# One transformer layer: two gated feed-forwards around two sparse attentions

A Trainium2 kernel in raw Bass, and a series of changes to it. Each change is traced through the code, then its result is given.

The weights form one numbered sequence of units, which the sync engine loads into six `raw` slots. For each unit the scalar engine writes a high part to `whi` and the vector engine the remainder to `wlo`, four slots each, and the tensor engine multiplies high by high, high by low and low by high into PSUM. Feed-forward pairs, down projections, the attention projections with their attention steps, and the up and output projections follow in that order. Counting semaphores order the engines: `w_hi` and `w_lo` count split units, `unit_done` counts finished ones, and `n_lo`, `gate_scaled`, `h_lo` and others count activations. Long stretches run as hardware loops whose waits grow with the trip.

## The inputs

The reference program's inputs, by name, type and shape:

~~~text
x_prompt: float32 [1, 256, 1024]
x_sample: float32 [8, 4, 1024]
cache_k_a: float32 [1, 20, 128, 1, 64]
cache_v_a: float32 [1, 20, 128, 1, 64]
cache_kidx_a: float32 [1, 20, 128, 64]
cache_k_b: float32 [1, 20, 128, 2, 64]
cache_v_b: float32 [1, 20, 128, 2, 64]
page_table: int32 [8, 2]
ffn1_norm: float32 [1, 1024]
ffn1_w_in: float32 [1, 1024, 5504]
ffn1_w_out: float32 [1, 2752, 1024]
mix_norm: float32 [1, 1024]
w_in: float32 [1, 1024, 4040]
q_norm_a: float32 [1, 64]
k_norm_a: float32 [1, 64]
q_norm_b: float32 [1, 64]
k_norm_b: float32 [1, 64]
gate_bias: float32 [1, 2048]
w_up_a: float32 [1, 512, 1024]
w_up_b: float32 [1, 512, 1024]
w_out: float32 [1, 1024, 1024]
ffn2_norm: float32 [1, 1024]
ffn2_w_in: float32 [1, 1024, 5504]
ffn2_w_out: float32 [1, 2752, 1024]
~~~

## The kernel

This version passes the check below. Parts that the changes do not touch are left out, as marked.

~~~python
from contextlib import ExitStack
import numpy as np
import concourse.bass as bass
from concourse import mybir
F32 = mybir.dt.float32
F32R = mybir.dt.float32r
BF16 = mybir.dt.bfloat16
I32 = mybir.dt.int32
ALU = mybir.AluOpType
ACT = mybir.ActivationFunctionType
AX = mybir.AxisListType.X
P = 128
EPS = 1e-6
ROPE_THETA = 10000.0
NEG = -float(2.0 ** 100)
TAKEN = -3.0e38
TAKEN_LIMIT = -2.0e38
NP_TOK, N_SEQ, N_NEW = 256, 8, 4
NS_TOK = N_SEQ * N_NEW
N = NP_TOK + NS_TOK
PAST = 256
PAGE = 128
NPG = PAST // PAGE
HD = 64
HEADS = 8
TOPK_PROMPT = NP_TOK // 4
TOPK_SAMPLE = (PAST + N_NEW) // 4
NK_S = PAST + NS_TOK
D = 1024
KB = D // P
DFF = 2752
FB = -(-DFF // P)
FTAIL = DFF - (FB - 1) * P
NR, NU = 6, 4
AHEAD = NU
C_ID, C_SWAP, C_BLK, C_ONE = 0, P, 2 * P, 3 * P
C_COS, C_SIN = 4 * P, 4 * P + N
C_CAUSAL = C_SIN + N
C_MASKS = C_CAUSAL + 2 * P
C_EXP = C_MASKS + NK_S
C_EXPT = C_EXP + 2 * P
C_HSEL = C_EXPT + 2 * NS_TOK
C_ALL = C_HSEL + HEADS
def shape_constants():
# ... lines 45 to 47 left out
    pos = np.concatenate([np.arange(NP_TOK), np.tile(PAST + np.arange(N_NEW), N_SEQ)]).astype(np.float32)
    ang = (pos[None, :] * inv[:, None]).astype(np.float32)
    c[:, C_COS:C_COS + N] = np.tile(np.cos(ang), (4, 1))
    c[:, C_SIN:C_SIN + N] = np.tile(np.concatenate([-np.sin(ang), np.sin(ang)]), (2, 1))
# ... lines 52 to 101 left out
    def project(*cols):
        units.append((KB, sum(w for w, _ in cols), [(0, P, 0, KB, sum(w for w, _ in cols[:i]), w, "w_in", 0, at)
                                                    for i, (w, at) in enumerate(cols)]))
# ... lines 105 to 126 left out
def packed_weights(weights):
    units, _ = weight_plan()
    out = np.zeros((len(units), P, KB, P), np.float32)
    for v, (_, _, pieces) in enumerate(units):
        for p0, np_, k0, nk, c0, w, name, r0, s0 in pieces:
            piece = weights[name][r0:r0 + nk * np_, s0:s0 + w].reshape(nk, np_, w)
            out[v, p0:p0 + np_, k0:k0 + nk, c0:c0 + w] = piece.transpose(1, 0, 2)
    return out
U_QI, U_KA, U_KI, U_KB, U_VB, U_VW, U_QB, U_QA, U_GATE, U_END = 0, 4, 5, 6, 7, 8, 9, 13, 17, 33
NORMED = [U_KA, U_KB] + list(range(U_QB, U_QA + 4))
LAST_QUERY = {U_KB: 0, U_QB + 3: 1, U_QA + 3: 2}
ROTATED = [u for u in range(U_GATE) if u not in (U_VB, U_VW)]
GAIN_OF = {U_KA: 41, U_KB: 43} | {u: 42 for u in range(U_QB, U_QB + 4)} | {u: 40 for u in range(U_QA, U_QA + 4)}
GAIN_ROWS = 44
T_VB, T_VA, T_WI, T_ALL = 0, 2 * HD, 3 * HD, 3 * HD + HEADS
X_PARTS = ((0, 2), (2, 4), (4, KB))
WARM = 16
Y_PARTS = ((0, 4), (4, 6), (6, 7), (7, KB))
IDX, MOBA, DSA = 0, 1, 2
N_STEPS = 24
STEPS_OF_SLOT = {12 + i: [2 * i, 2 * i + 1] for i in range(4)} | {17 + 2 * i: [8 + 2 * i, 9 + 2 * i] for i in range(8)}
TOK_SLOT, SCORE_SLOT = 11, 16
ROT_DELAY = 3
SEARCH_SLOT, SEARCH_STEPS = 20, 3
def step_kind(m):
    kind, a = divmod(m, 8)
    return (kind, 1, a) if a < 4 else (kind, 0, a - 4) if a < 6 else (kind, 2, a - 6)
def step_heads(form, i):
    return (i % 2, [i - i % 2, i - i % 2 + 1], 2 * P) if form == 1 else (i, [0, 1, 2, 3], P)
def out_group(m):
    kind, form, i = step_kind(m)
    g = (kind - 1) * 3 + {1: 0, 0: 1, 2: 2}[form]
    return g, i == {1: 3, 0: 1, 2: 1}[form]
def build(nc, a, o):
    units, first = weight_plan()
    ctx = ExitStack()
    with ctx:
        sems = {}
        def sem(name):
            sems[name] = ctx.enter_context(nc.semaphore(name))
            return sems[name]
        here = [-(-nc.sbuf_base // 128) * 128]
        def sb(name, shape, dt=F32, at=None):
            size = int(np.prod(shape[1:])) * (2 if dt == BF16 else 4)
            where = here[0] if at is None else at
            t = nc.alloc_sbuf_tensor_at(name, shape, dt, offset=where)
            if at is None:
                here[0] += -(-size // 32) * 32
            return t, where
        def new(name, shape, dt=F32):
            return sb(name, shape, dt)[0]
# ... lines 178 to 238 left out
        ps = [ctx.enter_context(nc.psum_tensor(f"ps{i}", [P, 512], F32)) for i in range(8)]
        zloc = ([qi[:, i, :] for i in range(4)] + [kv[:, i, :] for i in range(5)]
                + [qb[:, i, :] for i in range(4)] + [qa[:, i, :] for i in range(4)])
        KT_OF = {IDX: 0, MOBA: 1, DSA: 2}
        Q_OF = {IDX: qi, MOBA: qb, DSA: qa}
        K_OF = {IDX: kv[:, 1, :], MOBA: kv[:, 2, :], DSA: kv[:, 0, :]}
# ... lines 245 to 269 left out
        LOOP_UNITS, LOOP_PAIRS = 12, 6
        G_LOOPS = FB // 2 // 3
        G_HEAD = 2
        D_LOOPS = D // P // 4
        FIRST_HALF = KB // 2
        PAGE_DMAS = 16 * 7 * N_SEQ * NPG
        MS_AFTER = (2, 1)
        SQUARES = (KB // 2, KB // 2 + 1, KB // 2 + 2)
        MS_BANK = (7, 0, 7)
        BANKS_FREE = 3
        DOWN_FREE = 3
        UP_A_BANK = (0, 1, 4, 5)
        UP_B_BANK = (7, 6, 2, 3)
        def landed(v):
            return 16 * (v // NR + 1)
        LANDED_A_TURN = 16 * (LOOP_UNITS // NR)
        def x_part(k):
            return next(i for i, (a_, b_) in enumerate(X_PARTS) if a_ <= k < b_)
        def index_among(u, those):
            return those.index(u)
        def sample_columns(ap, kind, s):
            order = "p (b s m t) -> p s m b t" if kind == MOBA else "p (b m s t) -> p s m b t"
            return ap.rearrange(order, b=N_SEQ, m=4, s=2, t=N_NEW)[:, s]
        def z_bank(u):
            return (6, 7, 1, 2)[u] if u < 4 else 6 + u % 2
        def last_of_bank(u):
            return u - 2 if u >= 6 else u - 4
        def out_views(t, bank, kind, form):
            if form < 2:
                return [(t[:, :, form * P:(form + 1) * P], bank[:, :].rearrange("p (m q) -> p m q", m=4))]
            halves = [slice(s * HD, (s + 1) * HD) for s in range(2)]
            return [(t[h, :, NP_TOK:N].rearrange("p m (b t) -> p m b t", t=N_NEW),
                     sample_columns(bank[h, 0:2 * P], kind, s)) for s, h in enumerate(halves)]
        block = ctx.enter_context(nc.Block())
        @block.sync
        def _(sp):
            def load_x(i):
                k0, k1 = X_PARTS[i]
                sp.dma_start(x[:, k0:k1, :], a["x"][:, k0:k1, :]).then_inc(x_in[i], 16)
            def load(v, it=None):
                at = 0 if it is None else LOOP_UNITS * it
                if v >= NR:
# ... lines 312 to 315 left out
                if v == 0:
                    half = slice(0, FIRST_HALF)
                    sp.dma_start(raw[:, 0, half, :], src[:, half, :]).then_inc(first_in, 16)
                    load_x(0)
                    load_x(1)
                    sp.dma_start(raw[:, 1, half, :], a["weights"][1][:, half, :]).then_inc(second_in, 16)
                    half = slice(FIRST_HALF, KB)
                    sp.dma_start(raw[:, 0, half, :], src[:, half, :]).then_inc(raw_in[0], 16)
                    load_x(2)
                elif v == 1:
                    half = slice(FIRST_HALF, KB)
                    sp.dma_start(raw[:, 1, half, :], src[:, half, :]).then_inc(raw_in[1], 16)
                else:
                    sp.dma_start(raw[:, v % NR, 0:nk, :], src[:, 0:nk, :]).then_inc(raw_in[v % NR], 16)
            for f in (1, 2):
                g0, d0 = first[f"G{f}"], first[f"D{f}"]
# ... lines 332 to 349 left out
        def _(pool):
            pool_ops = [0]
            def squares(r, ready, base):
                n = pool_ops[0]
                for k in range(KB + 1):
                    if k < KB:
# ... lines 356 to 358 left out
                        dst = sq_block[k % 2] if k else ssq
                        nc.gpsimd.tensor_tensor(dst, x[:, k, :], x[:, k, :], ALU.mult).then_inc(pool_chain, 1)
                    if k >= 2:
                        pool.wait_ge(pool_chain, n + 2 * k - 2)
                        ins = nc.gpsimd.tensor_tensor(ssq, ssq, sq_block[(k - 1) % 2], ALU.add)
                        ins.then_inc(*((pool_chain, 1) if k < KB else (squares_ready, 1)))
                pool_ops[0] += 2 * KB - 2
            for k in range(0, KB, 2):
                pool.wait_ge(x_squared, k + 2)
                nc.gpsimd.tensor_tensor(sq[:, k, :], sq[:, k, :], sq[:, k + 1, :], ALU.add).then_inc(squares_ready, 1)
            nc.gpsimd.dma_start(ptab[:], a["page_table"].rearrange("a b -> (a b)")[None, :]).then_inc(ptab_in, 16)
            pool.wait_ge(ptab_in, 16)
            n_pool = a["cache_v_a"].shape[0]
# ... lines 372 to 381 left out
            def sample_queries(kind):
                if kind == IDX:
                    nc.gpsimd.memset(qz[:], 0.0).then_inc(qz_zero, 1)
                    pool.wait_ge(qz_zero, 1)
                for s in range(2):
                    half = slice(s * HD, (s + 1) * HD)
                    dst = sample_columns(qz[half, kind, :], kind, s)
                    src = Q_OF[kind][half, :, NP_TOK:N].rearrange("p m (b t) -> p m b t", t=N_NEW)
                    nc.gpsimd.tensor_copy(dst, src).then_inc(qz_ready, 1)
                    pool.wait_ge(qz_ready, 2 * kind + s + 1)
            def weigh(m):
                kind, form, i = step_kind(m)
                nh, w = {1: (2, 2 * P), 0: (4, P), 2: (1, NK_S)}[form]
                pool.wait_ge(rinv_ready, m - 7)
                pool.wait_ge(soft_done, m + 1)
                pv = probs[:, m % 2, 0:nh * w].rearrange("p (h k) -> p h k", h=nh)
                r = rinv[:, 4 * m:4 * m + nh].unsqueeze(2).to_broadcast([P, nh, w])
                nc.gpsimd.tensor_tensor(pv, pv, r, ALU.mult).then_inc(probs_ready, 1)
# ... lines 400 to 428 left out
            squares(2, o_evac, 0)
        @block.scalar
        def _(act):
            act.dma_start(gains[:], a["gain_cols"]).then_inc(gains_in, 16)
            def split_hi(v, it=0):
                nk, w, _ = units[v]
                act.wait_ge(raw_in[v % NR], landed(v) + LANDED_A_TURN * it)
                if v >= NU:
                    act.wait_ge(unit_done, v - NU + 1 + LOOP_UNITS * it)
                nc.scalar.activation(whi[:, v % NU, 0:nk, 0:w], raw[:, v % NR, 0:nk, 0:w], ACT.Copy)\
                    .then_inc(w_hi, 1)
            def first_split_hi(v, half):
                act.wait_ge(raw_in[v] if half else (first_in, second_in)[v], 16)
                ks = slice(half * FIRST_HALF, (half + 1) * FIRST_HALF)
                nc.scalar.activation(whi[:, v, ks, :], raw[:, v, ks, :], ACT.Copy).then_inc(w_hi if half else first_hi, 1)
            def square(k):
                nc.scalar.activation(sq[:, k, :], x[:, k, :], ACT.Square).then_inc(x_squared, 1)
            preloads = [0]
            act.wait_ge(masks_ready, 1)
            def preload(function):
                c = 5 + preloads[0]
                preloads[0] += 1
                nc.scalar.activation(eps_col[:, c:c + 1], eps_col[:, 0:1], function)
            def root(r):
                act.wait_ge(ms_done, r + 1)
                nc.scalar.activation(rms, ps[MS_BANK[r]][:, 0:N], ACT.Sqrt, bias=eps_col[:, 0:1]).then_inc(root_ready, 1)
            def norm_hi(r, k, it=0):
                if r == 0:
                    act.wait_ge(x_in[x_part(k)], 16)
                elif r == 1:
                    act.wait_ge(down_evac, DOWN_FREE + k + 1 + 4 * it)
                else:
                    act.wait_ge(o_evac, k + 1)
                at = slice(k, k + 1) if isinstance(it, int) else bass.ds(4 * it + k, 1)
                g = slice(KB * r + k, KB * r + k + 1) if isinstance(it, int) else bass.ds(4 * it + KB * r + k, 1)
                nc.scalar.activation(nhi[:, at, :], x[:, at, :], ACT.Copy, scale=gains[:, g]).then_inc(n_hi, 1)
            preload(ACT.Copy)
            first_split_hi(0, 0)
            act.wait_ge(gains_in, 16)
            for k in range(KB):
                norm_hi(0, k)
                if k == FIRST_HALF - 1:
                    first_split_hi(1, 0)
                    first_split_hi(0, 1)
            act.dma_start(cst[:], a["constants"]).then_inc(consts_in, 16)
            first_split_hi(1, 1)
            for v in (2, 3):
                split_hi(v)
                for k in range(4 * (v - 2), 4 * (v - 1)):
                    square(k)
            def pair(f, p, it=0):
                v = first[f"G{f}"] + 2 * p + 1
                gp = (f - 1) * FB + p
                w = P if p < FB - 1 else FTAIL
                if p == 0:
                    preload(ACT.Sqrt)
                    split_hi(v - 1 + AHEAD)
                    split_hi(v + AHEAD)
                    root(0 if f == 1 else 2)
                    preload(ACT.Silu)
                    split_hi(v + 1 + AHEAD)
                if p == FB - 2:
                    split_hi(v - 1 + AHEAD)
                    split_hi(v + AHEAD)
                act.wait_ge(gate_scaled, gp + 1 + LOOP_PAIRS * it)
                nc.scalar.activation(act_tmp[0:w, p % 2, 0, :], act_tmp[0:w, p % 2, 0, :], ACT.Silu).then_inc(silu_done, 1)
                if p not in (0, FB - 2):
                    if p > 1:
                        split_hi(v - 1 + AHEAD, it)
                    if p < FB - 1:
                        split_hi(v + AHEAD, it)
                act.wait_ge(prod_ready, gp + 1 + LOOP_PAIRS * it)
                at = slice(p, p + 1) if isinstance(it, int) else bass.ds(LOOP_PAIRS * it + p, 1)
                nc.scalar.activation(hhi[0:w, at, :], tmp[0:w, p % 2, :, :], ACT.Copy).then_inc(h_hi, 1)
            def gate_up(f):
                for p in range(G_HEAD):
                    pair(f, p)
                with act.Fori(0, G_LOOPS) as it:
                    for p in range(G_HEAD, G_HEAD + LOOP_PAIRS):
                        pair(f, p, it)
                for p in range(G_HEAD + G_LOOPS * LOOP_PAIRS, FB):
                    pair(f, p)
            def down_turn(it):
                v0 = first["D1"]
                for j in range(LOOP_UNITS):
                    if j % 6 >= 4:
                        norm_hi(1, 2 * (j // 6) + j % 6 - 4, it)
                    split_hi(v0 + j + AHEAD, it)
            gate_up(1)
            with act.Fori(0, D_LOOPS) as it:
                down_turn(it)
            vp = first["P"]
            def evict(m):
                n = m - 8
                act.wait_ge(probsT_done, n + 1)
                if n >= 2:
                    act.wait_ge(pv_done, n - 1)
                if step_kind(m)[1] == 2:
                    nc.scalar.activation(probsT[:, n % 2, 0:256], ps[2 + n % 2][:, 0:256], ACT.Copy)
                    nc.scalar.activation(probsT[0:NS_TOK, n % 2, 256:384], ps[2 + n % 2][0:NS_TOK, 256:384],
                                         ACT.Copy).then_inc(probsT_ready, 1)
                else:
                    nc.scalar.activation(probsT[:, n % 2, :], ps[2 + n % 2][:, :], ACT.Copy).then_inc(probsT_ready, 1)
            def attend(m):
# ... lines 533 to 545 left out
                else:
                    act.wait_ge(max_done, m - 7)
                    for h in range(nh):
                        ins = nc.scalar.activation(probs[:, m % 2, h * w:(h + 1) * w], ps[m % 2][:, h * w:(h + 1) * w],
                                                   ACT.Exp, bias=nmax[:, 4 * m + h:4 * m + h + 1],
                                                   accum_out=rsum[:, 4 * m + h:4 * m + h + 1])
                    ins.then_inc(soft_done, 1)
            def outputs_hi(m):
                if m >= 8 and out_group(m)[1]:
                    g = out_group(m)[0]
                    kind, form, _ = step_kind(m)
                    act.wait_ge(pv_done, m - 8 + 1)
                    dst_t = bhi if kind == MOBA else ahi
                    for dst, src in out_views(dst_t, ps[5 - g % 2], kind, form):
                        ins = nc.scalar.activation(dst, src, ACT.Copy)
                    ins.then_inc(out_hi, 1)
            for u in range(U_END):
                last_root = u - 1 == NORMED[-1]
# ... lines 564 to 583 left out
                if u - 1 in NORMED:
                    i = index_among(u - 1, NORMED)
                    act.wait_ge(zms_done, i + 1)
                    if i >= 2:
                        act.wait_ge(zn_ready, i - 1)
                    nc.scalar.activation(roots[:, i % 2, :], ps[5][:, 0:N], ACT.Sqrt, bias=eps_col[:, 0:1]).then_inc(zroot_ready, 1)
                    if i == len(NORMED) - 1:
                        preload(ACT.Exp)
# ... lines 592 to 607 left out
            def gate(j):
                for b in (j, 8 + j):
                    act.wait_ge(z_ready, U_GATE + b + 1)
                    nc.scalar.activation(gates[:, b, :], gates[:, b, :], ACT.Sigmoid,
                                         bias=gains[:, 24 + b:25 + b]).then_inc(sig_ready, 1)
# ... lines 613 to 634 left out
        def _(dve):
            chained = [0]
            def link(ins):
                chained[0] += 1
                ins.then_inc(dve_chain, 1)
                dve.wait_ge(dve_chain, chained[0])
            def split_lo(v, it=0):
                nk, w, _ = units[v]
                dve.wait_ge(w_hi, v + 1 + LOOP_UNITS * it)
                nc.vector.tensor_tensor(wlo[:, v % NU, 0:nk, 0:w], raw[:, v % NR, 0:nk, 0:w],
                                        whi[:, v % NU, 0:nk, 0:w].bitcast(F32), ALU.subtract).then_inc(w_lo, 1)
            def first_split_lo(v, half):
                if half:
                    dve.wait_ge(w_hi, v + 1)
                else:
                    dve.wait_ge(first_hi, v + 1)
                ks = slice(half * FIRST_HALF, (half + 1) * FIRST_HALF)
                nc.vector.tensor_tensor(wlo[:, v, ks, :], raw[:, v, ks, :], whi[:, v, ks, :].bitcast(F32),
                                        ALU.subtract).then_inc(w_lo if half else first_lo, 1)
# ... lines 654 to 658 left out
            for c in (40, 42):
                nc.vector.tensor_scalar(gains[:, c:c + 1], gains[:, c:c + 1], HD ** -0.5, None, ALU.mult).then_inc(scaled_gains, 1)
            def norm_lo(r, k, it=0):
                dve.wait_ge(n_hi, KB * r + k + 1 + 4 * it)
                at = slice(k, k + 1) if isinstance(it, int) else bass.ds(4 * it + k, 1)
                g = slice(KB * r + k, KB * r + k + 1) if isinstance(it, int) else bass.ds(4 * it + KB * r + k, 1)
                nc.vector.scalar_tensor_tensor(nlo[:, at, :], x[:, at, :], gains[:, g], nhi[:, at, :].bitcast(F32),
                                               ALU.mult, ALU.subtract).then_inc(n_lo, 1)
            def inverse_rms(r):
                dve.wait_ge(root_ready, r + 1)
                link(nc.vector.reciprocal(rstd[:], rms))
            first_split_lo(0, 0)
            for k in range(KB):
                norm_lo(0, k)
                if k == FIRST_HALF - 1:
                    first_split_lo(1, 0)
                    first_split_lo(0, 1)
            first_split_lo(1, 1)
            for v in (2, 3):
                split_lo(v)
            dve.wait_ge(consts_in, 16)
            nc.vector.tensor_copy(idb[:], c_(C_ID, P)).then_inc(masks_ready, 1)
            nc.vector.tensor_copy(causalb[:], c_(C_CAUSAL, 2 * P)).then_inc(masks_ready, 1)
            def pair(f, p, it=0):
                v = first[f"G{f}"] + 2 * p + 1
                gp = (f - 1) * FB + p
                bank, up_bank, w, up = ps[2 * (p % 3)], ps[2 * (p % 3) + 1], P, slice(0, P)
                if p == FB - 1:
                    up_bank, w, up = bank, FTAIL, slice(FTAIL, 2 * FTAIL)
                if p == 0:
                    split_lo(v - 1 + AHEAD)
                    split_lo(v + AHEAD)
                    inverse_rms(0 if f == 1 else 2)
                    split_lo(v + 1 + AHEAD)
                if p == FB - 2:
                    split_lo(v - 1 + AHEAD)
                    split_lo(v + AHEAD)
                dve.wait_ge(unit_done, v + 1 + LOOP_UNITS * it if p < FB - 2 else first[f"D{f}"])
                nc.vector.tensor_tensor(act_tmp[0:w, p % 2, 0, :], bank[0:w, 0:N], rstd[0:w, :],
                                        ALU.mult).then_inc(gate_scaled, 1)
                if gp >= 2:
                    dve.wait_ge(h_lo, gp - 1 + LOOP_PAIRS * it)
                nc.vector.tensor_tensor(tmp[0:w, p % 2, 0, :], up_bank[up, 0:N], rstd[up, :],
                                        ALU.mult).then_inc(pair_free, 1)
                if p not in (0, 1, FB - 2):
                    split_lo(v - 1 + AHEAD, it)
                dve.wait_ge(silu_done, gp + 1 + LOOP_PAIRS * it)
                dve.wait_ge(pair_free, gp + 1 + BANKS_FREE + LOOP_PAIRS * it)
                nc.vector.tensor_tensor(tmp[0:w, p % 2, 0, :], act_tmp[0:w, p % 2, 0, :], tmp[0:w, p % 2, 0, :],
                                        ALU.mult).then_inc(prod_ready, 1)
                if p not in (0, FB - 2, FB - 1):
                    split_lo(v + AHEAD, it)
                dve.wait_ge(h_hi, gp + 1 + LOOP_PAIRS * it)
                at = slice(p, p + 1) if isinstance(it, int) else bass.ds(LOOP_PAIRS * it + p, 1)
                dst = hlo[:, at, :] if p < FB - 1 else hhi[FTAIL:2 * FTAIL, at, :]
                nc.vector.tensor_tensor(dst, tmp[0:w, p % 2, :, :], hhi[0:w, at, :].bitcast(F32),
                                        ALU.subtract).then_inc(h_lo, 1)
            def gate_up(f):
                for p in range(G_HEAD):
                    pair(f, p)
                with dve.Fori(0, G_LOOPS) as it:
                    for p in range(G_HEAD, G_HEAD + LOOP_PAIRS):
                        pair(f, p, it)
                for p in range(G_HEAD + G_LOOPS * LOOP_PAIRS, FB):
                    pair(f, p)
# ... lines 724 to 749 left out
            def search_step(c):
                for work, rounds, final, mask, last_count in searches:
                    r = work.shape[0]
                    if 0 <= c < rounds:
                        link(nc.vector.max(best[0:r, :], work[:]))
                        if c == rounds - 1 and last_count:
                            link(nc.vector.memset(best[0:r, last_count:8], TAKEN))
                        link(nc.vector.match_replace(work[:], best[0:r, :], work[:], TAKEN))
                    if c == rounds:
                        link(nc.vector.tensor_scalar(work[:], work[:], TAKEN_LIMIT, NEG, ALU.is_gt, ALU.mult))
                        nc.vector.tensor_tensor(final[:], work[:], mask, ALU.add).then_inc(sel_ready, 1)
                    c -= rounds + 1
            def attend(m):
                if 8 <= m < N_STEPS:
                    kind, form, i = step_kind(m)
                    nh, w = {1: (2, 2 * P), 0: (4, P), 2: (1, NK_S)}[form]
                    dve.wait_ge(logits_done, m + 1)
                    nc.vector.tensor_reduce(nmax[:, 4 * m:4 * m + nh], ps[m % 2][:, 0:nh * w].rearrange("p (h k) -> p h k", h=nh),
                                            AX, ALU.max, negate=True).then_inc(max_done, 1)
                if m == 8:
                    dve.wait_ge(score_ps, 2)
                    nc.vector.tensor_tensor(acc_s[:], ps[3][0:NS_TOK, 0:NK_S], c_(C_MASKS, NK_S, NS_TOK), ALU.add)\
                        .then_inc(score_ready, 1)
                    dve.wait_ge(score_ready, 1)
            def attend_late(m):
                if m < 6:
# ... lines 776 to 780 left out
                    for j, b in enumerate(blocks):
# ... lines 782 to 785 left out
                        if j == len(blocks) - 1:
                            ins.then_inc(idx_acc, 1)
                            dve.wait_ge(idx_acc, m + 1)
                        else:
# ... lines 790 to 794 left out
            def outputs_lo(m):
                if m >= 8 and out_group(m)[1]:
                    g = out_group(m)[0]
                    kind, form, _ = step_kind(m)
                    dve.wait_ge(out_hi, g + 1)
                    lo_t, hi_t = (blo, bhi) if kind == MOBA else (alo, ahi)
                    for (dst, src), (hi, _) in zip(out_views(lo_t, ps[5 - g % 2], kind, form),
                                                   out_views(hi_t, ps[5 - g % 2], kind, form)):
                        ins = nc.vector.tensor_tensor(dst, src, hi.bitcast(F32), ALU.subtract)
                    ins.then_inc(out_lo, 1)
            for u in range(U_END):
                for m in STEPS_OF_SLOT.get(u, []):
# ... lines 807 to 814 left out
                if u == 0:
                    split_lo(vp + AHEAD)
                    inverse_rms(1)
                dve.wait_ge(unit_done, vp + u + 1)
                bank = ps[z_bank(u)]
                if u < U_GATE:
                    w = units[vp + u][1]
                    nc.vector.tensor_tensor(zloc[u][0:w], bank[0:w, 0:N], rstd[0:w, :], ALU.mult).then_inc(z_ready, 1)
                else:
                    nc.vector.tensor_tensor(gates[:, u - U_GATE, :], bank[:, 0:N], rstd[:], ALU.mult).then_inc(z_ready, 1)
                if u:
                    split_lo(vp + u + AHEAD)
# ... lines 827 to 854 left out
            def merged_lo(j):
                dve.wait_ge(m_hi, j + 1)
                nc.vector.tensor_tensor(mlo[:, j, :], tmp[:, j % 2, 0, :], mhi[:, j, :].bitcast(F32), ALU.subtract).then_inc(m_lo, 1)
            def gate_b(j):
                dve.wait_ge(sig_ready, 2 * j + 2)
                dve.wait_ge(up_b_done, j + 1)
                nc.vector.tensor_tensor(gates[:, 8 + j, :], gates[:, 8 + j, :], ps[UP_B_BANK[j % 4]][:, 0:N],
                                        ALU.mult).then_inc(b_gated, 1)
# ... lines 863 to 894 left out
        def _(pe):
            def unit(v, out, xs, it=0, kl=None, start=True, stop=True, x_sem=None, x_base=0, done=None):
                nk, w, _ = units[v]
                if v < 2:
                    pe.wait_ge(first_lo, v + 1)
                else:
                    pe.wait_ge(w_lo, v + 1 + LOOP_UNITS * it)
                ks = range(nk) if kl is None else kl
                for i, k in enumerate(ks):
                    if v < 2 and k == FIRST_HALF:
                        pe.wait_ge(w_lo, v + 1)
                    if x_sem:
                        pe.wait_ge(x_sem, x_base + k + 1)
                    hi, lo, r = xs(k)
                    h, l = whi[0:r, v % NU, k, 0:w], wlo[0:r, v % NU, k, 0:w]
                    nc.tensor.matmul(out[0:w, 0:N], h, hi, start=start and i == 0, stop=False)
                    nc.tensor.matmul(out[0:w, 0:N], h, lo, start=False, stop=False)
                    ins = nc.tensor.matmul(out[0:w, 0:N], l, hi, start=False, stop=stop and done is not False and i == len(ks) - 1)
                if done is not False:
                    ins.then_inc(unit_done if done is None else done, 1)
            def tail_block(v, out):
                last = units[v][0] - 1
                nc.tensor.matmul(out[:, 0:N], whi[:, v % NU, last, :], hhi[:, FB - 1, :], start=False, stop=False)
                nc.tensor.matmul(out[:, 0:N], wlo[:, v % NU, last, :], hhi[:, FB - 1, :],
                                 start=False, stop=True).then_inc(unit_done, 1)
            ident = c_(C_ID, P)
            pe.wait_ge(warm_ready, 1)
            for _ in range(WARM):
                nc.tensor.matmul(ps[MS_BANK[0]][:, :], warm[:, 0:P], warm[:], start=True, stop=True)
            def mean_square(r):
                if r == 0:
                    pe.wait_ge(consts_in, 16)
                pe.wait_ge(squares_ready, SQUARES[r])
                sums = [sq[:, k, :] for k in range(0, KB, 2)] if r == 0 else [ssq]
                for i, s in enumerate(sums):
                    ins = nc.tensor.matmul(ps[MS_BANK[r]][:, 0:N], c_(C_ONE, P), s, start=i == 0, stop=i == len(sums) - 1)
                ins.then_inc(ms_done, 1)
            normed = lambda k: (nhi[:, k, :], nlo[:, k, :], P)
            def two_units(v, outs, cut, x_base, between=None):
                for g in range(2):
                    unit(v + g, outs[g], normed, kl=range(cut), done=False, x_sem=n_lo, x_base=x_base)
                if between is not None:
                    mean_square(between)
                for g in range(2):
                    unit(v + g, outs[g], normed, kl=range(cut, KB), start=False, x_sem=n_lo, x_base=x_base)
            def pair(f, p, it=0, r=None):
                v = first[f"G{f}"] + 2 * p
                pe.wait_ge(pair_free, (f - 1) * FB + p + 1 + LOOP_PAIRS * it)
                if r == 0:
                    two_units(v, ps[0:2], FIRST_HALF, 0)
                    return
                for g in range(2):
                    if r is not None and g == 0:
                        unit(v + g, ps[2 * (p % 3) + g], normed, it, x_sem=n_lo, x_base=KB * r)
                    else:
                        unit(v + g, ps[2 * (p % 3) + g], normed, it)
                    if p < G_HEAD and 2 * p + g == MS_AFTER[f - 1]:
                        mean_square((0, 2)[f - 1])
            def gate_up(f, r):
                for p in range(G_HEAD):
                    pair(f, p, r=r if p == 0 else None)
                with pe.Fori(0, G_LOOPS) as it:
                    for p in range(G_HEAD, G_HEAD + LOOP_PAIRS):
                        pair(f, p, it)
                v = first[f"G{f}"] + 2 * (FB - 2)
                for i, (p, g) in enumerate(((FB - 2, 0), (FB - 1, 0), (FB - 2, 1))):
                    if g == 0:
                        pe.wait_ge(pair_free, (f - 1) * FB + p + 1)
                    unit(v + i, ps[2 * (p % 3) + g], normed)
            def down_turn(f, it, q0=0):
                v = first[f"D{f}"] + 6 * q0
                for q in range(2):
                    pe.wait_ge(down_evac, KB * (f - 1) + 2 * (q0 + q) + DOWN_FREE - 2 + 4 * it)
                    for t in range(3):
                        pe.wait_ge(h_lo, (f - 1) * FB + min(FB, KB * (t + 1)))
                        for m in range(2):
                            hidden = lambda k, t=t: (hhi[:, KB * t + k, :], hlo[:, KB * t + k, :], P)
                            unit(v + 6 * q + 2 * t + m, ps[(6, 4)[q] + m], hidden, it, start=t == 0, stop=t == 2,
                                 kl=range(KB if t < 2 else FB - 1 - 2 * KB), done=None if t < 2 else False)
                            if t == 2:
                                tail_block(v + 6 * q + 2 * t + m, ps[(6, 4)[q] + m])
# ... lines 976 to 978 left out
            def logits(m):
# ... lines 980 to 985 left out
                if i == 0 and form == 1:
                    pe.wait_ge(z_final, index_among({IDX: U_KI, MOBA: U_QB + 3, DSA: U_QA + 3}[kind], ROTATED) + 1)
                if form == 2:
                    pe.wait_ge(qz_ready, 2 * (kind + 1))
# ... lines 990 to 1007 left out
                else:
# ... lines 1009 to 1016 left out
                    for j, b in enumerate(blocks):
                        for half in range(2):
# ... lines 1019 to 1023 left out
                            if j == nh - 1:
                                ins.then_inc(logits_done, 1)
            def sample_scores():
                pe.wait_ge(wexp_ready, 2)
                for g in range(2):
                    pe.wait_ge(soft_done, 6 + g + 1)
                    nc.tensor.matmul(ps[3][0:NS_TOK, 0:NK_S], wexp[:, g, :], probs[:, g, 0:NK_S],
                                     start=g == 0, stop=g == 1).then_inc(score_ps, 1)
            def probs_T(m):
# ... lines 1033 to 1045 left out
                else:
                    for j in range(4):
                        ins = nc.tensor.transpose(bank[:, j * P:(j + 1) * P], pr[:, j * P:(j + 1) * P], ident)
                ins.then_inc(probsT_done, 1)
            def outputs(m):
                n = m - 8
                kind, form, i = step_kind(m)
                g, _ = out_group(m)
                bank = ps[5 - g % 2]
                pe.wait_ge(probsT_ready, n + 2)
                if i == 0 and g >= 2:
# ... lines 1057 to 1061 left out
                if form == 2:
                    if kind == DSA:
                        pe.wait_ge(va2_ready, 2)
                    v_new = va2[:, :] if kind == DSA else tok[0:NS_TOK, 2, T_VB:T_VA]
                    for i in range(2):
                        pT = probsT[:, i, :]
                        cols = slice(i * P, (i + 1) * P)
                        nc.tensor.matmul(bank[:, cols], v_new, pT[0:NS_TOK, 2 * P:3 * P], start=True, stop=False)
                        for b in range(4):
                            for j in range(NPG):
                                pg = (4 * i + b) * NPG + j
                                last = b == 3 and j == NPG - 1
                                rhs = pT[:, j * P + 32 * b:j * P + 32 * b + 32]
                                dst = slice(i * P + 32 * b, i * P + 32 * b + 32)
                                for s in range(2):
                                    half = slice(s * HD, (s + 1) * HD)
                                    values = vb_pg[:, pg, half] if kind == MOBA else va_pg[:, pg, :]
                                    ins = nc.tensor.matmul(bank[half, dst], values, rhs, start=False, stop=last)
                        ins.then_inc(pv_done, 1)
                else:
                    _, blocks, w = step_heads(form, i)
                    tiles = w // P
                    for j, b in enumerate(blocks):
                        for t in range(tiles):
                            for half in range(2):
                                vc = T_VA if kind == DSA else T_VB + half * HD
                                c0 = (j * tiles + t) * P
                                ins = nc.tensor.matmul(bank[half * HD:(half + 1) * HD, b * P:(b + 1) * P],
                                                       tok[:, t, vc:vc + HD], probsT[:, half, c0:c0 + P],
                                                       start=t == 0, stop=t == tiles - 1)
                                if j == len(blocks) - 1 and t == tiles - 1:
                                    ins.then_inc(pv_done, 1)
            vp = first["P"]
            for u in range(U_END):
                steps = STEPS_OF_SLOT.get(u, [])
                if steps:
                    logits(steps[0])
                if u == TOK_SLOT:
                    pe.wait_ge(z_ready, U_VW + 1)
                    for t in range(3):
                        r = P if t < 2 else NS_TOK
                        tc_ = slice(t * P, t * P + r)
                        for b, w, c0 in ((3, P, T_VB), (4, HD + HEADS, T_VA)):
                            ins = nc.tensor.transpose(ps[(2, 3, 0)[t]][0:r, c0:c0 + w], kv[0:w, b, tc_], cst[0:w, C_ID:C_ID + w])
                        ins.then_inc(tok_T, 1)
                if u >= 4:
                    pe.wait_ge(z_ready, last_of_bank(u) + 1)
                if u == 0:
                    two_units(vp, (ps[z_bank(0)], ps[z_bank(1)]), KB - 1, KB, between=1)
                elif u > 1:
                    unit(vp + u, ps[z_bank(u)], normed)
                if u - 1 in NORMED:
                    i = index_among(u - 1, NORMED)
                    pe.wait_ge(zsq_ready, i + 1)
                    if i:
                        pe.wait_ge(zroot_ready, i)
                    nc.tensor.matmul(ps[5][:, 0:N], c_(C_BLK, P), act_tmp[:, i % 2, 0, :], start=True, stop=True).then_inc(zms_done, 1)
                if u - ROT_DELAY in ROTATED:
                    i = index_among(u - ROT_DELAY, ROTATED)
                    pe.wait_ge(z_ready, u - ROT_DELAY + 1)
                    if u - ROT_DELAY in NORMED:
                        pe.wait_ge(zn_ready, index_among(u - ROT_DELAY, NORMED) + 1)
                    if i:
                        pe.wait_ge(rot_ready, i)
                    nc.tensor.matmul(ps[4][:, 0:N], c_(C_SWAP, P), zloc[u - ROT_DELAY], start=True, stop=True).then_inc(swapped, 1)
                if u == TOK_SLOT:
                    pe.wait_ge(tok_ready, 3)
                    for g in range(2):
                        ins = nc.tensor.matmul(ps[3][:, g * HEADS:(g + 1) * HEADS], c_(C_EXP + g * P, P, NS_TOK),
                                               tok[0:NS_TOK, 2, T_WI:T_ALL], start=True, stop=True)
                    ins.then_inc(wexp_ps, 1)
                if u == SCORE_SLOT:
                    sample_scores()
# ... lines 1135 to 1168 left out
WIDE_GAINS = "ffn1_norm mix_norm ffn2_norm gate_bias".split()
HEAD_GAINS = "q_norm_a k_norm_a q_norm_b k_norm_b".split()
LAYER_WEIGHTS = "ffn1_w_in ffn1_w_out w_in w_up_a w_up_b w_out ffn2_w_in ffn2_w_out".split()
def kernel(**inputs):
# ... lines 1173 to 1179 left out
    rows = [get(n).reshape(-1, P) for n in WIDE_GAINS] + [np.tile(get(n).reshape(1, HD), (1, 2)) for n in HEAD_GAINS]
# ... lines 1181 to 1190 left out
    a = {n: nc.dram_tensor(f"in_{n}", v.shape, mybir.dt.from_np(v.dtype), kind="ExternalInput").ap()
         for n, v in laid.items()}
    o = {"y": nc.dram_tensor("out_y", (P, KB, N), F32, kind="ExternalOutput").ap()}
    for name, w in (("k_a", HD), ("v_a", HD), ("kidx", HD), ("k_b", P), ("v_b", P)):
        o[name] = nc.dram_tensor(f"out_{name}", (w, N), F32, kind="ExternalOutput").ap()
# ... lines 1196 to 1204 left out
~~~

## The check

Each version is built for the chip and then run in the instruction-level simulator with its race detector on. The run must end, and the outputs must be finite and agree with the reference within bounds. A version can fail by a data race (a PSUM bank conflict among them), a semaphore race, a deadlock, NaN or inf, wrong values, a read of memory that it has not written, or a refusal by the build. The simulator fills memory that was never written with NaN and refuses most reads of bytes that still belong to an earlier tile.

## Change 1, to the kernel above

~~~diff
--- before.py
+++ after.py
@@ -1073,10 +1073,12 @@
                                 last = b == 3 and j == NPG - 1
                                 rhs = pT[:, j * P + 32 * b:j * P + 32 * b + 32]
                                 dst = slice(i * P + 32 * b, i * P + 32 * b + 32)
-                                for s in range(2):
-                                    half = slice(s * HD, (s + 1) * HD)
-                                    values = vb_pg[:, pg, half] if kind == MOBA else va_pg[:, pg, :]
-                                    ins = nc.tensor.matmul(bank[half, dst], values, rhs, start=False, stop=last)
+                                if kind == MOBA:
+                                    ins = nc.tensor.matmul(bank[:, dst], vb_pg[:, pg, :], rhs, start=False, stop=last)
+                                else:
+                                    for s in range(2):
+                                        ins = nc.tensor.matmul(bank[s * HD:(s + 1) * HD, dst], va_pg[:, pg, :], rhs,
+                                                               start=False, stop=last)
                         ins.then_inc(pv_done, 1)
                 else:
                     _, blocks, w = step_heads(form, i)
~~~

In `outputs`, the MOBA sample branch replaces two 64-row matmuls per page, one per value of `s`, with one 128-row matmul from `vb_pg[:, pg, :]`; the DSA branch keeps its two. Two things are to be checked: whether each half of `bank[:, dst]` receives the same columns of `vb_pg` as before, and whether the `start=False` matmuls still accumulate on what the `v_new` matmul left in both halves.

For `s = 0` the removed code put columns 0 to 63 of `vb_pg` on partitions 0 to 63, and for `s = 1` columns 64 to 127 on partitions 64 to 127. A matmul is `lhsT.T @ rhs`, so output partition r takes stationary column r. With `vb_pg[:, pg, :]` and `bank[:, dst]`, partition r again takes column r, over the same 128 keys and the same 32 columns of `rhs`. Each half receives what it received.

`tok[0:NS_TOK, 2, T_VB:T_VA]` is 128 columns wide, so the `start=True` matmul writes all 128 partitions of `cols`. The Trainium skill's "PSUM — Partial Sum Buffer" page states that this sets the written bits of those columns in every quadrant written, and that matmuls complete in program order. Each `dst`, at `i * P + 32 * b` with b up to 3, lies inside `cols`, so both halves add. The bank-wide clearing at `i = 1` comes after the last page of `i = 0`. `pv_done` still rises once per `i`, on the last matmul.

Verdict: it passes the check.

Result: the version passed the check.

## Change 2, to the kernel above

~~~diff
--- before.py
+++ after.py
@@ -438,7 +438,10 @@
                 nc.scalar.activation(whi[:, v % NU, 0:nk, 0:w], raw[:, v % NR, 0:nk, 0:w], ACT.Copy)\
                     .then_inc(w_hi, 1)
             def first_split_hi(v, half):
-                act.wait_ge(raw_in[v] if half else (first_in, second_in)[v], 16)
+                if v or half:
+                    act.wait_ge(raw_in[v], 16)
+                else:
+                    act.wait_ge(first_in, 16)
                 ks = slice(half * FIRST_HALF, (half + 1) * FIRST_HALF)
                 nc.scalar.activation(whi[:, v, ks, :], raw[:, v, ks, :], ACT.Copy).then_inc(w_hi if half else first_hi, 1)
             def square(k):
@@ -467,11 +470,11 @@
             act.wait_ge(gains_in, 16)
             for k in range(KB):
                 norm_hi(0, k)
-                if k == FIRST_HALF - 1:
-                    first_split_hi(1, 0)
+                if k == 3:
                     first_split_hi(0, 1)
             act.dma_start(cst[:], a["constants"]).then_inc(consts_in, 16)
-            first_split_hi(1, 1)
+            for half in range(2):
+                first_split_hi(1, half)
             for v in (2, 3):
                 split_hi(v)
                 for k in range(4 * (v - 2), 4 * (v - 1)):
~~~

The scalar engine runs `first_split_hi(1, 0)` after the `norm_hi` loop, just before `first_split_hi(1, 1)`, and both await `raw_in[1]`, with `second_in` no longer awaited. Two things are to be checked: whether the vector engine's unchanged `first_split_lo` order is still served by `first_hi` and `w_hi`, and whether `raw_in[1]` at 16 guarantees that the first half of `raw[:, 1]` has landed.

On the scalar engine `first_hi` becomes 1 first, `w_hi` becomes 1 after `norm_hi(0, 3)`, and after the last `norm_hi` come `first_hi` 2 and `w_hi` 2. The vector engine halts after `norm_lo(0, 3)` in `first_split_lo(1, 0)`, which awaits `first_hi` 2. Meanwhile the scalar engine's waits, past its opening `masks_ready` wait, are on `first_in`, `raw_in`, `x_in` and `gains_in`, all raised by DMAs, so it runs on and raises that count. `first_split_lo(0, 1)` then finds `w_hi` at 1 or more, the other `norm_lo` calls find `n_hi` at 8, and `first_split_lo(1, 1)` gets `w_hi` 2.

`raw[:, 1]` is filled by two DMAs on the sync engine's queue: the first half in `load(0)`, the second, with `raw_in[1]`, in `load(1)`. Both span 128 partitions, so both use all 16 DMA engines. The Trainium skill's page "DMA: Bandwidth & Descriptors" states that an engine's semaphore increment lands only after every earlier write from that engine. All 16 increments of `raw_in[1]` therefore follow each engine's share of the first half.

Verdict: it passes the check.

Result: the version passed the check.

## Change 3, on top of change 1

~~~diff
--- before.py
+++ after.py
@@ -467,11 +467,11 @@
             act.wait_ge(gains_in, 16)
             for k in range(KB):
                 norm_hi(0, k)
-                if k == FIRST_HALF - 1:
-                    first_split_hi(1, 0)
+                if k == 3:
                     first_split_hi(0, 1)
             act.dma_start(cst[:], a["constants"]).then_inc(consts_in, 16)
-            first_split_hi(1, 1)
+            for half in range(2):
+                first_split_hi(1, half)
             for v in (2, 3):
                 split_hi(v)
                 for k in range(4 * (v - 2), 4 * (v - 1)):
@@ -481,12 +481,11 @@
                 gp = (f - 1) * FB + p
                 w = P if p < FB - 1 else FTAIL
                 if p == 0:
-                    preload(ACT.Sqrt)
                     split_hi(v - 1 + AHEAD)
                     split_hi(v + AHEAD)
+                    preload(ACT.Sqrt)
                     root(0 if f == 1 else 2)
                     preload(ACT.Silu)
-                    split_hi(v + 1 + AHEAD)
                 if p == FB - 2:
                     split_hi(v - 1 + AHEAD)
                     split_hi(v + AHEAD)
~~~

On the scalar engine, `first_split_hi(1, 0)` moves after the `norm_hi` loop; in `pair` at `p == 0`, `preload(ACT.Sqrt)` moves after two splits and `split_hi(v + 1 + AHEAD)` is removed. Two things are to be checked: whether `split_hi` still runs once for every unit, so that `w_hi` matches its waiters, and whether `first_hi` and `w_hi` still serve `first_split_lo` in its order.

At `p == 0`, where v = 1, the scalar engine calls `split_hi` for units 4 and 5 and then `root`. At `p == 1`, where v = 3, `if p > 1` bars `split_hi(v - 1 + AHEAD, it)`, which is unit 6, and the next call splits unit 7. Units 0 to 5 bring `w_hi` to 6, and unit 6 has no call left.

The vector engine at `p == 0` still runs `split_lo(v + 1 + AHEAD)`, unit 6, which awaits `w_hi` 7. The seventh increment could come only from `split_hi(7)` in pair 1. Ahead of it, in pair 0, the scalar engine stands at `act.wait_ge(gate_scaled, gp + 1 + LOOP_PAIRS * it)`, value 1. The vector engine first raises `gate_scaled` after the very `split_lo` where it stands. Each count lies behind the other engine's wait.

The other place lies earlier and holds. After the scalar engine's opening `masks_ready` wait, which the change leaves alone, `first_hi` reaches 2 and `w_hi` 1 and then 2 without the scalar engine awaiting the vector engine, so `first_split_lo` is served in its order.

Verdict: it deadlocks.

Result: the version deadlocked.

~~~text
DeadlockException: Deadlock detected!
simulate(): machine quiescent with 15 timeline(s) still parked — deadlock:
  Core 0: DVE waits for ACT, ACT waits for DVE.
  The program has branches, so an instruction said to be still to come may never run.
  Core 0: DVE is stuck at I-2383 (TensorTensor, kernel.py:643): w_hi (Sem124) is 6 and must be >= 7. ACT I-1269 (Activation, kernel.py:438) wo
~~~

## Change 4, to the kernel above

~~~diff
--- before.py
+++ after.py
@@ -689,7 +689,6 @@
                     split_lo(v - 1 + AHEAD)
                     split_lo(v + AHEAD)
                     inverse_rms(0 if f == 1 else 2)
-                    split_lo(v + 1 + AHEAD)
                 if p == FB - 2:
                     split_lo(v - 1 + AHEAD)
                     split_lo(v + AHEAD)
@@ -700,7 +699,7 @@
                     dve.wait_ge(h_lo, gp - 1 + LOOP_PAIRS * it)
                 nc.vector.tensor_tensor(tmp[0:w, p % 2, 0, :], up_bank[up, 0:N], rstd[up, :],
                                         ALU.mult).then_inc(pair_free, 1)
-                if p not in (0, 1, FB - 2):
+                if p not in (0, FB - 2):
                     split_lo(v - 1 + AHEAD, it)
                 dve.wait_ge(silu_done, gp + 1 + LOOP_PAIRS * it)
                 dve.wait_ge(pair_free, gp + 1 + BANKS_FREE + LOOP_PAIRS * it)
~~~

On the vector engine, `pair` drops `split_lo(v + 1 + AHEAD)` at `p == 0` and admits `split_lo(v - 1 + AHEAD, it)` at `p == 1`. Two things are to be checked: whether `split_lo` still covers every unit once and in order, so that `w_lo` counts units, and whether the later call finds its `wlo` slot released and closes no wait cycle with the tensor and scalar engines.

`pair` has v = 2p + 1 counted from the first gate unit. At `p == 0` the vector engine now splits units 4 and 5. At `p == 1`, v = 3, the widened test admits `split_lo(v - 1 + AHEAD, it)`, unit 6, and the later `split_lo(v + AHEAD, it)` splits unit 7. From `p == 2` on the calls are 8, 9 and so forth, so each unit has one call in order and `w_lo` reaches v + 1 with unit v.

Unit 6 uses `wlo` slot 2, last read by unit 2. Its split awaits `w_hi` 7, which `split_hi` raised after `unit_done` 3, so unit 2 has left the slot. That `split_hi` runs in the scalar engine's pair 0, before its `gate_scaled` wait, and so needs no work of the vector engine's pair.

Ahead of the moved call stands the wait for `unit_done` 4. Units 0 to 3 need only `w_lo` up to 4, given before pair 0, and units 4 and 5 have 5 and 6 from pair 0. Nothing on this chain needs unit 6. For `f == 2` the extra `h_lo` wait asks 22, the pairs of `f == 1`.

Verdict: it passes the check.

Result: the version passed the check.

## Change 5, on top of change 1

~~~diff
--- before.py
+++ after.py
@@ -493,8 +493,7 @@
                 act.wait_ge(gate_scaled, gp + 1 + LOOP_PAIRS * it)
                 nc.scalar.activation(act_tmp[0:w, p % 2, 0, :], act_tmp[0:w, p % 2, 0, :], ACT.Silu).then_inc(silu_done, 1)
                 if p not in (0, FB - 2):
-                    if p > 1:
-                        split_hi(v - 1 + AHEAD, it)
+                    split_hi(v - 1 + AHEAD, it)
                     if p < FB - 1:
                         split_hi(v + AHEAD, it)
                 act.wait_ge(prod_ready, gp + 1 + LOOP_PAIRS * it)
@@ -670,10 +669,10 @@
             first_split_lo(0, 0)
             for k in range(KB):
                 norm_lo(0, k)
-                if k == FIRST_HALF - 1:
-                    first_split_lo(1, 0)
+                if k == 3:
                     first_split_lo(0, 1)
-            first_split_lo(1, 1)
+            for half in range(2):
+                first_split_lo(1, half)
             for v in (2, 3):
                 split_lo(v)
             dve.wait_ge(consts_in, 16)
~~~

The scalar engine's `pair` now also calls `split_hi(v - 1 + AHEAD, it)` at `p == 1`, and the vector engine runs `first_split_lo(1, 0)` after its `norm_lo` loop. Two things are to be checked: whether `first_lo` and `w_lo` still reach `two_units` without a cycle, and whether `split_hi` runs exactly once per unit across `p == 0` and `p == 1`, so that `w_hi` counts units.

On the vector engine `first_lo` now becomes 2 after all eight `norm_lo` calls, and `w_lo` becomes 1 before it and 2 after it. These calls await `first_hi`, `w_hi` and `n_hi`, which the scalar engine raises without awaiting the tensor engine. `two_units` merely waits longer at `pe.wait_ge(first_lo, v + 1)`, so this place closes no cycle.

At `p == 0`, v = 1, the scalar engine calls `split_hi(v + 1 + AHEAD)`, unit 6. At `p == 1`, v = 3, the call now freed from `if p > 1` is `split_hi(v - 1 + AHEAD, it)`, unit 6 again. Both splits of unit 6 were counted in pair 0, `w_hi` and `w_lo` at 7, so unit 12 is free to load. Its slot is 12 % 6 = 0, the same `raw[:, 0]`, and it takes `raw_in[0]` to 48. The second call awaits only `landed(6)` = 32 and `unit_done` 3, so it reads `raw[:, 0]` with nothing ordering it against that load.

`w_hi` would also run one ahead, releasing `split_lo(7)` early, but only once this second call completes; its unordered read comes first.

Verdict: it fails with a data race.

Result: the version failed with a data race.

~~~text
RaceCondition: Single-core race (core 0)
READ(raw_49) without proper synchronization with prior op WRITE(raw_49) that updates raw_in0 to 48, but this READ only waited on raw_in0 >= 32. The prior op is SDMA packets on HWDGE queue of SP (qSPDynamicHW) engines 0,1,2,3,4,5,6,7,8,9,10,11,12,13,14,15 (#17 on engine 0).
Prior Instruction I-153 :  SP DMACopy out=[dt.float32@raw_49_set:[[6144, 128], [1, 1024]], R64[SP_bcreg0_lo:SP_bcreg0_hi]] in=[dt.float32@in_weights_set:R[SP_tmp_151][[1024, 128], [1, 1024]], R64[SP_bcreg0_lo:SP_bcreg0_hi]] queue=qSPDynamicHW mode=Copy oob_is_err=True cce_op=AluOpType.bypass single_packet=False ant_dge_precooked=True  update:S[raw_in0]+=16
[cut]
~~~
